# A change to a kernel

A Trainium2 kernel in Tile for eight cores. Each change is traced through the code before it is run; then its result is given, and at the end why.

## The inputs

From the reference program:

~~~python
D_MODEL = 1024
BATCH = 1
SEQ = 2048
DEPTH = 1
D_MIX = D_MODEL
D_CONV = D_MIX // 2
CONV_KERNEL = 31
D_GLA_V = D_MIX - D_CONV
D_GLA_K = D_GLA_V // 2
GLA_HEADS = 4
HEAD_K = D_GLA_K // GLA_HEADS
HEAD_V = D_GLA_V // GLA_HEADS
GATE_RANK = 16
GATE_TAU = 16.0
CHUNK = 64
D_FF = ((8 * D_MODEL + 3 * 256 - 1) // (3 * 256)) * 256
D_IN = 2 * D_CONV + 2 * D_GLA_K + 2 * D_GLA_V + GATE_RANK
EPS = 1e-6
kernel_name = "hybrid_conv_gla_adaln_block"
_drawn_inputs = setup_float32
def setup_float32(seed: int = 0) -> dict:
    key = jax.random.key(0)
    ks = jax.random.split(key, 20)
    f32 = jnp.float32
    def nrm(k, shape, scale):
        return jax.random.normal(k, shape, f32) * scale
    return {
        "x": nrm(ks[0], (BATCH, SEQ, D_MODEL), 1.0),
        "c": nrm(ks[1], (BATCH, D_MODEL), 1.0),
        "w_ada": nrm(ks[2], (DEPTH, D_MODEL, 6 * D_MODEL), D_MODEL ** -0.5),
        "b_ada": nrm(ks[3], (DEPTH, 6 * D_MODEL), 0.02),
        "g_mix": 1.0 + nrm(ks[4], (DEPTH, D_MODEL), 0.02),
        "w_in": nrm(ks[5], (DEPTH, D_MODEL, D_IN), D_MODEL ** -0.5),
        "conv_w": nrm(ks[6], (DEPTH, CONV_KERNEL, D_CONV), CONV_KERNEL ** -0.5),
        "conv_b": nrm(ks[7], (DEPTH, D_CONV), 0.02),
        "ln_g": 1.0 + nrm(ks[8], (DEPTH, D_CONV), 0.02),
        "ln_b": nrm(ks[9], (DEPTH, D_CONV), 0.02),
        "w_a2": nrm(ks[10], (DEPTH, GATE_RANK, D_GLA_K), GATE_RANK ** -0.5),
        "b_a2": nrm(ks[11], (DEPTH, D_GLA_K), 0.02),
        "gla_norm_g": 1.0 + nrm(ks[12], (DEPTH, HEAD_V), 0.02),
        "w_out": nrm(ks[13], (DEPTH, D_MIX, D_MODEL), D_MIX ** -0.5),
        "g_ffn": 1.0 + nrm(ks[14], (DEPTH, D_MODEL), 0.02),
        "w_ffn_in": nrm(ks[15], (DEPTH, D_MODEL, 2 * D_FF), D_MODEL ** -0.5),
        "w_ffn_out": nrm(ks[16], (DEPTH, D_FF, D_MODEL), D_FF ** -0.5),
        "w_ada_final": nrm(ks[17], (D_MODEL, 2 * D_MODEL), D_MODEL ** -0.5),
        "b_ada_final": nrm(ks[18], (2 * D_MODEL,), 0.02),
        "g_final": 1.0 + nrm(ks[19], (D_MODEL,), 0.02),
    }
def setup_float32(seed=0):
    import zlib
    import numpy as np
    out = dict(_drawn_inputs(seed))
    spreads = {}
    factors = {'g_mix': 4.868,
     'conv_b': 48.919,
     'ln_g': 64.0,
     'ln_b': 64.0,
     'b_a2': 8.0,
     'gla_norm_g': 8.0,
     'g_ffn': 15.584,
     'g_final': 9.499,
     'b_ada_final': 3.147}
    for name, (base, spread) in spreads.items():
        noise = np.random.default_rng([zlib.crc32(name.encode()), seed]).standard_normal(out[name].shape)
        drawn = base * np.exp(spread * noise) if base else spread * noise
        out[name] = __import__('jax').numpy.asarray(drawn.astype(out[name].dtype))
    for name, factor in factors.items():
        out[name] = (out[name] * factor).astype(out[name].dtype)
    return out
def setup_inputs():
    return {k: jnp.asarray(v).astype(jnp.bfloat16) for k, v in setup_float32(0).items()}
~~~

## The kernel

This version passes the check below. Parts that the changes do not touch are left out, as marked.

~~~python
import math
import ml_dtypes
import numpy as np
from concourse import bass, mybir
from concourse.libnrt import PhysicalAddress
from concourse.replica_groups import get_dma_mask_from_physical, logical_to_physical_core_id
F32 = mybir.dt.float32
BF = mybir.dt.bfloat16
I32 = mybir.dt.int32
ACT = mybir.ActivationFunctionType
ALU = mybir.AluOpType
ENG = mybir.EngineType
NR = 8
TOK = 256
D = 1024
KC = 8
HALO = 32
W = TOK + HALO
UW = W + 2
ZW = TOK + 28
DFF = 2816
NF = DFF // 128
EPS = 1e-6
O_CV, O_CG, O_Q, O_K, O_V, O_OG, O_A = 0, 512, 1024, 1280, 1536, 2048, 2560
CLAMP = 40.0 * 16.0
CORES = ("core_a", "core_b", "hbm")
SPLIT = 4
def input_shard_spec():
    return {
        "c": (None, CORES),
        "w_ada": (None, CORES, None),
        "w_ada_final": (CORES, None),
    }
def kernel(tc, ins, outs):
    nc = tc.nc
    G = [list(range(NR))]
# ... lines 37 to 40 left out
    cb_np[:, 256:288] = np.tile(np.eye(32), (4, 1))
# ... lines 42 to 53 left out
    V, S, P, PE, SP = nc.vector, nc.scalar, nc.gpsimd, nc.tensor, nc.sync
    def after(ins, dep):
        tc.add_manual_dep(ins.ins, dep.ins.name, mybir.DependencyInfo(mybir.DependencyClass.Sync, mybir.DependencyReason.DATA), reason="pace")
    def T(pool, shape, dt, name, **kw):
        return pool.tile(list(shape), dt, name=name, tag=kw.pop("tag", name), **kw)
# ... lines 59 to 63 left out
    ):
        def PS(shape, dt, tag, name):
            bufs = {"mm": 4, "tp": 2, "oo": 2}[tag]
            return ps.tile(list(shape), dt, name=name, tag=tag, bufs=bufs)
        def rsq(o, v, add, n):
            P.tensor_scalar(v, v, add, None, ALU.add)
            P.tensor_tensor(o, v, mhalf[:, 0:n], ALU.pow)
        bulk = []
        def load(o, i, deep=3, dep=None):
            d = SP.dma_start(out=o, in_=i)
            if dep is not None:
                after(d, dep)
            if len(bulk) >= deep:
                after(d, bulk[-deep])
            bulk.append(d)
        base_cm = tc.sbuf_pool(name="base", bufs=1)
# ... lines 80 to 82 left out
        V.memset(wina[:], 0.0)
        wada = [T(base, [128, 2048], BF, "wada%d" % i, tag="wada", bufs=3) for i in range(3)]
        cwz = T(base, [128, 16, 8], BF, "cwz")
        dgz = T(base, [128, 16, 8, 32], BF, "dgz")
        hT = T(base, [128, KC, W], BF, "hT")
        wa2 = T(base, [16, 256], BF, "wa2")
        gnb = T(base, [128, 128], BF, "gnb")
        evB = [T(cst, [36, 512], BF, "evB%d" % i) for i in range(3)]
        front_cm = tc.sbuf_pool(name="front", bufs=1)
        front = front_cm.__enter__()
        cstb = T(cst, [128, 804], BF, "cstb")
        ident, maskb, id32, sel4, selr = cstb[:, 0:128], cstb[:, 128:256], cstb[:, 256:288], cstb[0:36, 288:292], cstb[0:36, 292:804]
        ccol = T(cst, [128, 1], BF, "ccol")
        SP.dma_start(out=ccol[:], in_=ins["c"][0, :].unsqueeze(1))
        wadah = [wada[0][:].rearrange("p (j h c) -> p h j c", j=4, h=2)[:, h, :, :] for h in range(2)]
        wadav = [ins["w_ada"][0, :, 0:2048].rearrange("p (j h c) -> p h j c", j=4, h=2)[:, h, :, :] for h in range(2)]
        S.dma_start(out=wadah[0], in_=wadav[0])
        S.dma_start(out=ident, in_=cb_d[:, 0:128])
        pid = nc.sync.partition_id()
        xt = T(cst, [128, 2, D], BF, "xt")
        xh = T(front, [HALO, D], BF, "xh")
        xr = ins["x"][0, bass.ds(pid * TOK, TOK), :].rearrange("(b p) d -> p b d", p=128)
        SP.dma_start(out=xt[:, 0, :], in_=xr[:, 0, :])
        SP.dma_start(out=wadah[1], in_=wadav[1])
        SP.dma_start(out=xt[:, 1, :], in_=xr[:, 1, :])
# ... lines 108 to 117 left out
        S.activation(warm0[:], deps[:], ACT.Sqrt)
        SP.dma_start(out=prm[2:18, :], in_=ins["b_ada"][0, 0:2048].rearrange("(a b) -> a b", b=128))
        SP.dma_start(out=prm[18:26, :], in_=ins["g_mix"][0, :].rearrange("(a b) -> a b", b=128))
        SP.dma_start(out=prm[0:2, :], in_=ins["b_a2"][0, :].rearrange("(a b) -> a b", b=128))
        SP.dma_start(out=cstb[:, 128:804], in_=cb_d[:, 128:804])
        SP.dma_start(out=xh[:], in_=ins["x"][0, bass.ds((pid * TOK + (2048 - HALO)) % 2048, HALO), :])
        wv = ins["w_in"][0, :, :].rearrange("(k p) n -> p k n", p=128)
        def load_in(c0, c1, k0=0, k1=KC, dep=None):
            load(win[:, k0:k1, c0:c1], wv[:, k0:k1, c0:c1], dep=dep)
        load(wina[:, :, 0:16], wv[:, :, O_A: O_A + 16])
        rk = T(cst, [128, 16], F32, "rk")
        onesf = T(cst, [128, 256], F32, "onesf")
# ... lines 130 to 136 left out
        def mod_partial(w, name, dt, pool):
            p = PS([128, 512], F32, "mm", "pm_" + name)
            for j in range(4):
                PE.matmul(p[32 * j: 32 * j + 32, :], lhsT=cact[:], rhs=w[:, 512 * j: 512 * j + 512], start=True, stop=True, tile_position=(0, 32 * j))
            sb = T(pool, [128, 512], dt, "sm_" + name)
            return p, sb
        junk = T(front, [128, D], BF, "junk")
        junk2 = T(front, [128, D], BF, "junk2")
        rs = T(cst, [128, 3], F32, "rs")
        ssb = T(front, [128, 2], F32, "ssb")
        def x_half(b):
            V.tensor_tensor_reduce(junk2[:, 0:512], xt[:, b, 0:512], xt[:, b, 0:512], 1.0, D * EPS, ALU.mult, ALU.add, ss[:, 2 * b: 2 * b + 1])
            S.activation(junk[:, 0:512], xt[:, b, 512:1024], ACT.Square, accum_out=ssb[:, b:b + 1])
            S.activation(rs[:, 2 * b: 2 * b + 1], ssb[:, b:b + 1], ACT.Sqrt, bias=ss[:, 2 * b: 2 * b + 1])
# ... lines 151 to 153 left out
        def mod_a(h):
            for j in range(4):
                PE.matmul(pmA[32 * j: 32 * j + 32, 256 * h: 256 * h + 256], lhsT=cact[:], rhs=wadah[h][:, j, :], start=True, stop=True, tile_position=(0, 32 * j))
        def warm_up(n, w=512):
            p = PS([128, w], F32, "mm", "pwarm")
            for _ in range(n):
                PE.matmul(p[:], lhsT=onesm[:], rhs=wada[0][:, 0:w], start=True, stop=True)
        xn = T(front, [128, 2, D], BF, "xn")
        def x_norm(b):
            V.reciprocal(rs[:, 2 * b: 2 * b + 1], rs[:, 2 * b: 2 * b + 1])
            V.tensor_scalar(xn[:, b, :], xt[:, b, :], rs[:, 2 * b: 2 * b + 1], None, ALU.mult)
        mod_a(0)
        S.copy(smA[:, 0:256], pmA[:, 0:256])
# ... lines 167 to 169 left out
        smA_done = S.copy(smA[:, 256:512], pmA[:, 256:512])
        load_in(O_K, O_K + 256, dep=smA_done)
        SP.dma_start(out=wa2[:], in_=ins["w_a2"][0, :, :])
        load_in(O_V, O_V + 512, 0, 4)
        load_in(O_V, O_V + 512, 4, 8)
        with tc.collective(replica_groups=G, shared_outs=[evA[:]], sems=1) as cc:
            inc = cc.remote_dma_broadcast_einops(evA[:], smA[0:128:32, :], remote_sem=cc.sems[0], repeat="R p f -> S (R p) f")
            x_norm(0)
            x_half(1)
            S.activation(junk[0:HALO, :], xh[:], ACT.Square, accum_out=ss[0:HALO, 1:2])
            S.activation(rs[0:HALO, 1:2], ss[0:HALO, 1:2], ACT.Sqrt, bias=deps[0:HALO, :])
            cc.wait_inc(cc.sems[0], inc, acquire=[evA[:]])
        xnh = T(base, [HALO, D], BF, "xnh")
        prmT = T(cst, [128, 26], F32, "prmT")
        prm2T = T(cst, [128, 20], F32, "prm2T")
        cbT, lgT, lbT = (prm2T[:, a:a + 4] for a in (8, 12, 16))
        ba2T = prmT[:, 0:2]
        g32 = T(cst, [128, 16], F32, "g32")
        nb2 = T(cst, [128, 2], F32, "nb2")
        xT = [PS([128, 3, TOK], BF, "oo", "xT0"), PS([128, 3, TOK], BF, "oo", "xT1"), PS([128, 2, TOK], BF, "tp", "xT2")]
        def x_transpose(b):
            for k in range(KC):
                PE.transpose(xT[k // 3][:, k % 3, 128 * b: 128 * b + 128], xn[:, b, 128 * k: 128 * k + 128], ident)
        warm_up(2)
        x_transpose(0)
        pr0 = PS([128, 64], BF, "mm", "pr0")
        PE.transpose(pr0[:, 0:26], prm[:], ident[0:26, 0:26])
        x_norm(1)
        V.tensor_copy(prmT[:], pr0[:, 0:26])
        V.tensor_scalar(g32[:, 0:8], prmT[:, 18:26], 32.0, None, ALU.mult)
        mA = PS([128, 4, 4], F32, "mm", "mA")
        for cc_ in range(4):
            PE.matmul(mA[:, cc_, :], lhsT=evA[:, 128 * cc_: 128 * cc_ + 128], rhs=sel4[0:32, :], start=True, stop=True)
        mAs = T(cst, [128, 4, 4], F32, "mAs")
        V.tensor_tensor(mAs[:], mA[:].rearrange("p c j -> p j c"), prmT[:, 2:18].rearrange("p (j c) -> p j c", c=4), ALU.add)
        sh1 = mAs[:, 0:2, :].rearrange("p j c -> p (j c)")
        A1 = T(cst, [128, 8], F32, "A1")
        V.scalar_tensor_tensor(A1[:], mAs[:, 2:4, :].rearrange("p j c -> p (j c)"), 1.0, g32[:, 0:8], ALU.add, ALU.mult)
        warm_up(1)
        x_transpose(1)
        V.tensor_scalar(nb2[:], ba2T, -1.0, None, ALU.mult)
        KORD = (0, 3, 1, 4, 2, 5, 6, 7)
        for k in KORD:
            src = xT[k // 3][:, k % 3, :]
            if k // 3 != 1:
                V.tensor_scalar(hT[:, k, HALO:], src, A1[:, k:k + 1], sh1[:, k:k + 1], ALU.mult, ALU.add)
            else:
                S.activation(hT[:, k, HALO:], src, ACT.Identity, bias=sh1[:, k:k + 1], scale=A1[:, k:k + 1])
        V.reciprocal(rs[0:HALO, 1:2], rs[0:HALO, 1:2])
        V.tensor_scalar(xnh[:], xh[:], rs[0:HALO, 1:2], None, ALU.mult)
        def halo():
            xhT = PS([128, KC, HALO], BF, "tp", "xhT")
            for k in range(KC):
                PE.transpose(xhT[:, k, :], xnh[:, 128 * k: 128 * k + 128], ident[0:HALO, 0:HALO])
            return xhT
        def halo_evac(xhT):
            xhs = T(mid, [128, 2 * KC, HALO], F32, "xhs", tag="f2", bufs=2)[:, 0:KC, :]
            V.tensor_tensor(xhs, xhT[:], A1[:].unsqueeze(2).to_broadcast([128, KC, HALO]), ALU.mult)
            V.tensor_tensor(hT[:, :, 0:HALO], xhs, sh1.unsqueeze(2).to_broadcast([128, KC, HALO]), ALU.add)
        front_cm.__exit__(None, None, None)
        mid_cm = tc.sbuf_pool(name="mid", bufs=1)
        mid = mid_cm.__enter__()
        load_in(O_Q, O_Q + 256)
        prm2 = T(mid, [20, 128], BF, "prm2")
        cwr = T(mid, [128, 128], BF, "cwr2")
        P.memset(cwr[:], 0.0)
        SP.dma_start(out=cwr[0:124, :], in_=ins["conv_w"][0, :, :].rearrange("k (b c) -> (k b) c", c=128))
        SP.dma_start(out=prm2[0:8, :], in_=ins["g_ffn"][0, :].rearrange("(a b) -> a b", b=128))
        SP.dma_start(out=prm2[8:12, :], in_=ins["conv_b"][0, :].rearrange("(a b) -> a b", b=128))
        SP.dma_start(out=prm2[12:16, :], in_=ins["ln_g"][0, :].rearrange("(a b) -> a b", b=128))
        SP.dma_start(out=prm2[16:20, :], in_=ins["ln_b"][0, :].rearrange("(a b) -> a b", b=128))
        load(wada[1][:], ins["w_ada"][0, :, 2048:4096])
        load(wada[2][:], ins["w_ada"][0, :, 4096:6144])
        wada.append(T(base, [128, 2048], BF, "wada3", tag="wada", bufs=3))
        load(wada[3][:], ins["w_ada_final"][:, :])
        SP.dma_start(out=rk[:], in_=rank_d[bass.ds(pid, 1), :, :].rearrange("o p f -> p (o f)"))
        for h in range(2):
            load_in(O_CG + 256 * h, O_CG + 256 * h + 256)
            load_in(O_CV + 256 * h, O_CV + 256 * h + 256)
        for i in range(3):
            src = ins["b_ada_final"][:] if i == 2 else ins["b_ada"][0, 2048 * (i + 1): 2048 * (i + 2)]
            SP.dma_start(out=evB[i][32:36, :], in_=src.rearrange("(a b) -> a b", b=512))
        SP.dma_start(out=gnb[:], in_=ins["gla_norm_g"][0, :].partition_broadcast(128))
        load_in(O_OG, O_OG + 512, 0, 4)
        load_in(O_OG, O_OG + 512, 4, 8)
        gl = T(cst, [96, 512], BF, "gl")
        P.memset(gl[:], 0.0)
        wout = T(wgt, [128, KC, D], BF, "wout")
        wov = ins["w_out"][0, :, :].rearrange("(k p) n -> p k n", p=128)
        wfi = ins["w_ffn_in"][0, :, :].rearrange("(k p) n -> p k n", p=128)
        wg, wu = [], []
        def load_ffn(g, pool=wgt, tag="", bufs=3):
            a = T(pool, [128, KC, 256], BF, "wg%d" % g, tag="wg" + tag, bufs=bufs)
            b = T(pool, [128, KC, 256], BF, "wu%d" % g, tag="wu" + tag, bufs=bufs)
            load(a[:], wfi[:, :, g * 256: g * 256 + 256])
            load(b[:], wfi[:, :, DFF + g * 256: DFF + g * 256 + 256])
            wg.append(a)
            wu.append(b)
        def proj_T(col, m, n0, name):
            p = PS([128, W - n0], F32, "mm", name)
            for k in range(KC):
                PE.matmul(p[0:m, :], lhsT=win[:, k, col: col + m], rhs=hT[:, k, n0:], start=k == 0, stop=k == KC - 1)
            return p
        evG = T(mid, [128, NR, 260], BF, "evG")
        ccm = tc.collective(replica_groups=G, shared_outs=[evG[:]] + [e[0:32, :] for e in evB], sems=2)
        cc = ccm.__enter__()
        pa = PS([128, TOK], F32, "mm", "pa")
        pks = [PS([128, TOK], F32, "mm", "pk%d" % hp) for hp in range(2)]
        LAG = 2
        for i in range(KC + LAG):
            for p, m, col, j in ((pa, wina, 0, i), (pks[0], win, O_K, i - LAG), (pks[1], win, O_K + 128, i - LAG)):
                if 0 <= j < KC:
                    PE.matmul(p[:], lhsT=m[:, KORD[j], col: col + 128], rhs=hT[:, KORD[j], HALO:], start=j == 0, stop=j == KC - 1)
        aT = T(mid, [16, TOK], BF, "aT")
        S.copy(aT[:], pa[0:16, :])
        qs = T(mid, [128, 4, 128], BF, "qs")
        ks = T(mid, [128, 4, 128], BF, "ks")
        for hp in range(2):
            p = pks[hp]
            V.tensor_copy(ks[:, 2 * hp: 2 * hp + 2, :], p[:].rearrange("p (b t) -> p b t", b=2))
        zp = PS([128, 2, TOK], F32, "mm", "zp")
        for hp in range(2):
            PE.matmul(zp[:, hp, :], lhsT=wa2[:, 128 * hp: 128 * hp + 128], rhs=aT[:], start=True, stop=True)
        sp_ = T(mid, [128, 2, TOK], F32, "sp_")
        C = T(mid, [128, 4, 128], F32, "C")
        for hp in range(2):
            S.activation(sp_[:, hp, :], zp[:, hp, :], ACT.Softplus, bias=nb2[:, hp:hp + 1], scale=-1.0)
            V.tensor_tensor_scan(C[:, 2 * hp: 2 * hp + 2, :].rearrange("p a t -> p (a t)"), onesf[:], sp_[:, hp, :], 0.0, ALU.mult, ALU.add)
        warm = T(mid, [128, 1], F32, "warm")
        S.activation(warm[:], nb2[:, 0:1], ACT.Exp, scale=0.0)
        C4 = C[:].rearrange("p a (i t) -> p (a i) t", t=32)
        Cend = C[:].rearrange("p (h b) t -> p h b t", b=2)[:, :, :, 127]
        dU = T(mid, [128, 4, 128], F32, "dU", tag="f2", bufs=2)
        V.tensor_tensor(dU[:], C[:], C[:, :, 127:128].to_broadcast([128, 4, 128]), ALU.subtract)
        vv = T(mid, [128, 2, 512], BF, "vv")
        def proj_v(b):
            p = PS([128, 512], F32, "mm", "pv")
            for k in range(KC):
                PE.matmul(p[:], lhsT=hT[:, k, HALO + 128 * b: HALO + 128 * b + 128], rhs=win[:, k, O_V: O_V + 512], start=k == 0, stop=k == KC - 1)
            S.copy(vv[:, b, :], p[:])
        def proj_q(hp):
            p = proj_T(O_Q + 128 * hp, 128, HALO, "pq")
            S.activation(qs[:, 2 * hp: 2 * hp + 2, :], p[:].rearrange("p (b t) -> p b t", b=2), ACT.Copy, scale=0.125)
# ... lines 313 to 326 left out
        P.memset(Bs[:, 0:4:2, 0:1], 0.0)
        P.tensor_copy(Bs[:, :, 1:4], C[:, :, 31:127:32])
        P.tensor_copy(Bs[:, 1:4:2, 0:1], C[:, 0:4:2, 127:128])
        dI = T(mid, [128, 16, 32], F32, "dI")
        P.tensor_tensor(dI[:], C4, Bs[:].rearrange("p a (i o) -> p (a i) o", o=1).to_broadcast([128, 16, 32]), ALU.subtract)
        dB = T(mid, [128, 4, 128], F32, "dB")
        P.tensor_tensor(dB[:], C[:], Bs[:, :, 0:1].to_broadcast([128, 4, 128]), ALU.subtract)
        dm = T(mid, [128, 16, 32], F32, "dm", tag="f2", bufs=2)
        V.tensor_tensor(dm[:], C4, C4[:, :, 15:16].to_broadcast([128, 16, 32]), ALU.subtract)
        V.tensor_scalar(dm[:], dm[:], CLAMP, -CLAMP, ALU.min, ALU.max)
        xhT = halo()
        halo_evac(xhT)
        proj_v(1)
        em = T(mid, [128, 4, 128], BF, "em", tag="e1", bufs=2)
        ep = T(mid, [128, 4, 128], BF, "ep", tag="e1", bufs=2)
        dmf = dm[:].rearrange("p (a i) t -> p a (i t)", a=4)
        S.activation(em[:], dmf, ACT.Exp, scale=-1.0 / 16.0)
        S.activation(ep[:], dmf, ACT.Exp, scale=1.0 / 16.0)
        proj_q(0)
        pr2 = PS([128, 256], BF, "tp", "pr2")
        PE.transpose(pr2[:, 0:20], prm2[:], ident[0:20, 0:20])
        PE.transpose(pr2[:, 128:256], cwr[:], ident)
        V.tensor_copy(prm2T[:], pr2[:, 0:20])
        V.tensor_scalar(g32[:, 8:16], prm2T[:, 0:8], 32.0, None, ALU.mult)
        cwT = T(mid, [128, 128], BF, "cwT")
        V.tensor_scalar(cwT[:], pr2[:, 128:256], 0.5, None, ALU.mult)
        cw4 = cwT[:].rearrange("p (j s b) -> p s b j", s=4, b=4)
        cz4 = cwz[:].rearrange("p (b q) j -> p q b j", q=4)
        for s_ in range(4):
            for q in range(4):
                P.tensor_copy(cz4[32 * s_: 32 * s_ + 32, q, :, :], cw4[32 * q: 32 * q + 32, s_, :, :])
        kUtp = PS([128, 4, 128], BF, "tp", "kUtp")
        for a in range(4):
            PE.transpose(kUtp[:, a, :], kU[:, a, :], ident)
        kUt = T(mid, [128, 4, 128], BF, "kUt")
        V.tensor_copy(kUt[:], kUtp[:])
        dK = T(mid, [128, 4, 192], F32, "dK")
        koff = {1: 0, 2: 32, 3: 96}
        for i in range(1, 4):
            V.tensor_tensor(dK[:, :, koff[i]: koff[i] + 32 * i], C[:, :, 0: 32 * i], Bs[:, :, i:i + 1].to_broadcast([128, 4, 32 * i]), ALU.subtract)
        proj_q(1)
        smB, smB_done = [], []
        def mod_b(i):
            p, sb = mod_partial(wada[1 + i], "B%d" % i, BF, mid)
            smB_done.append(V.tensor_copy(sb[:], p[:]) if i % 2 else S.copy(sb[:], p[:]))
            smB.append(sb)
        Up = PS([128, 4, 128], F32, "oo", "Up")
        for hp in range(2):
            for b in range(2):
                for h2 in range(2):
                    hd = 2 * hp + h2
                    PE.matmul(Up[64 * h2: 64 * h2 + 64, 2 * hp + b, :], lhsT=kUt[:, 2 * hp + b, 64 * h2: 64 * h2 + 64], rhs=vv[:, b, 128 * hd: 128 * hd + 128], start=True, stop=True)
        mod_b(0)
        U0 = T(mid, [128, 2, 128], F32, "U0")
        V.tensor_copy(U0[:], Up[:].rearrange("p (h b) e -> p h b e", b=2)[:, :, 0, :])
        for hp in range(2):
            V.scalar_tensor_tensor(pay[:, 128 * hp: 128 * hp + 128], U0[:, hp, :], De[:, hp, 1:2], Up[:, 2 * hp + 1, :], ALU.mult, ALU.add)
        inc = cc.remote_dma_broadcast_einops(evG[:], pay[:], remote_sem=cc.sems[0], repeat="R p f -> S p R f")
        mod_b(1)
        mod_b(2)
        incb = 0
        for e, sb in zip(evB, smB):
            incb += cc.remote_dma_broadcast_einops(e[0:32, :], sb[0:128:32, :], remote_sem=cc.sems[1], repeat="R p f -> S (R p) f")
        def taps(eng, g0, n):
            eng.tensor_tensor(dgz[:, g0: g0 + n, :, :].rearrange("p g j c -> p (g j) c"), id32.unsqueeze(1).to_broadcast([128, 8 * n, 32]), cwz[:, g0: g0 + n, :].rearrange("p g j -> p (g j)").unsqueeze(2).to_broadcast([128, 8 * n, 32]), ALU.mult)
        ud = [nc.dram_tensor("ud%d" % h, [128, 2 * UW], BF, kind="Internal").ap() for h in range(2)]
        u = T(mid, [128, 4, UW], BF, "u")
        V.memset(u[:, :, W:UW], 0.0)
        Z = T(mid, [128, 16, ZW], BF, "Z")
        Z4 = Z[:].rearrange("p (b q) t -> p q b t", q=4)
        def conv_in(cb):
            pg = proj_T(O_CG + 128 * cb, 128, 0, "pcg")
            pc = proj_T(O_CV + 128 * cb, 128, 0, "pcv")
            tg = T(mid, [128, W], F32, "tg", bufs=2)
            S.activation(tg[:], pg[:], ACT.Tanh, scale=0.5)
            V.scalar_tensor_tensor(u[:, cb, 0:W], tg[:], 1.0, pc[:], ALU.add, ALU.mult)
        def z_out(h):
            V.tensor_scalar(u[:, 2 * h: 2 * h + 2, 0:HALO], u[:, 2 * h: 2 * h + 2, 0:HALO], rk[:, 8:9], None, ALU.mult)
            SP.dma_start(out=ud[h].rearrange("p (b t) -> p b t", b=2), in_=u[:, 2 * h: 2 * h + 2, :])
        def z_in(h):
            uv = ud[h].rearrange("(q c) (b t) -> c q b t", q=4, b=2)
            for s_ in range(4):
                SP.dma_start(out=Z[32 * s_: 32 * s_ + 32, 8 * h: 8 * h + 8, :].rearrange("c (b q) t -> c b q t", q=4), in_=uv[:, :, :, 2 + s_: 2 + s_ + ZW].rearrange("c q b t -> c b q t"))
        At = [T(mid, [128, 4, 128], BF, "At%d" % h2) for h2 in range(2)]
        for h2 in range(2):
            P.memset(At[h2][:], 0.0)
        Sb = T(mid, [128, 2, 2, 2, 128], BF, "Sb")
        P.memset(Sb[:], 0.0)
        qd = T(mid, [128, 4, 128], BF, "qd")
        kd = T(mid, [128, 4, 128], BF, "kd")
        qI = T(mid, [128, 4, 128], BF, "qI")
        qB = T(mid, [128, 4, 128], BF, "qB")
        eK = T(mid, [128, 4, 192], BF, "eK")
        kI = T(mid, [128, 4, 192], BF, "kI")
        V.tensor_tensor(qd[:], qs[:], em[:], ALU.mult)
        V.tensor_tensor(kd[:], ks[:], ep[:], ALU.mult)
        taps(P, 0, 4)
        cc.wait_inc(cc.sems[0], inc, acquire=[evG[:]])
        cc.wait_inc(cc.sems[1], incb, acquire=[e[0:32, :] for e in evB])
        ccm.__exit__(None, None, None)
        def load_wout(k, dep=None):
            load(wout[:, k:k + 2, :], wov[:, k:k + 2, :], dep=dep)
        conv_in(0)
        eI = T(mid, [128, 4, 128], BF, "eI", tag="e1", bufs=2)
        S.activation(eI[:], dI[:].rearrange("p (a i) t -> p a (i t)", a=4), ACT.Exp, scale=-1.0 / 16.0)
        S.activation(eK[:], dK[:], ACT.Exp, scale=1.0 / 16.0)
        V.tensor_tensor(qI[:], qs[:], eI[:], ALU.mult)
        for i in range(1, 4):
            V.tensor_tensor(kI[:, :, koff[i]: koff[i] + 32 * i], ks[:, :, 0: 32 * i], eK[:, :, koff[i]: koff[i] + 32 * i], ALU.mult)
        conv_in(1)
        z_out(0)
        load_wout(4)
        eB = T(mid, [128, 4, 128], BF, "eB", tag="e1", bufs=2)
        S.activation(eB[:], dB[:], ACT.Exp, scale=-1.0 / 16.0)
        V.tensor_tensor(qB[:], qs[:], eB[:], ALU.mult)
        Ctot = T(mid, [128, NR, 2], F32, "Ctot")
        V.tensor_tensor(Ctot[:], evG[:, :, 256:258], evG[:, :, 258:260], ALU.add)
        Tm = T(mid, [128, 2, 8], F32, "Tm")
        V.tensor_tensor(Tm[:].rearrange("p h r -> p r h"), Ctot[:], rk[:, 0:8].unsqueeze(2).to_broadcast([128, 8, 2]), ALU.mult)
        Pm = T(mid, [128, 2, 8], F32, "Pm")
        for hp in range(2):
            V.tensor_tensor_scan(Pm[:, hp, :], onesf[:, 0:8], Tm[:, hp, :], 0.0, ALU.mult, ALU.add)
        V.tensor_tensor(Tm[:], Pm[:], Pm[:, :, 7:8].to_broadcast([128, 2, 8]), ALU.subtract)
        Wr = T(mid, [128, 2, 8], F32, "Wr")
        S.activation(Wr[:], Tm[:], ACT.Exp, scale=1.0 / 16.0)
        taps(P, 4, 3)
        taps(P, 7, 3)
        conv_in(2)
        Wm = T(mid, [128, 8, 2], BF, "Wm")
        V.tensor_tensor(Wm[:].rearrange("p r h -> p h r"), Wr[:], rk[:, 0:8].unsqueeze(1).to_broadcast([128, 2, 8]), ALU.mult)
        taps(P, 10, 3)
        taps(P, 13, 3)
        V.tensor_scalar(gnb[:], gnb[:], math.sqrt(128.0), None, ALU.mult)
        prw = PS([96, 512], F32, "tp", "prw")
        for i in range(3):
            PE.matmul(prw[32 * i: 32 * i + 32, :], lhsT=selr[:, 0:512:16], rhs=evB[i][:], start=True, stop=True, tile_position=(0, 32 * i))
        rowf = T(cst, [96, 512], F32, "rowf")
        rowb = T(cst, [96, 512], BF, "rowb")
        rowg = T(cst, [96, 512], BF, "rowg")
        rowd = nc.dram_tensor("rowd", [4, D], BF, kind="Internal").ap()
        S.copy(rowb[:], prw[:])
        S.activation(rowf[64:96, :], prw[64:96, :], ACT.Copy, bias=32.0, scale=32.0)
        def row_store(i, src, r):
            SP.dma_start(out=rowd[i, :].rearrange("(a b) -> a b", b=512), in_=src[r: r + 16: 8, :])
        gt1 = T(cst, [128, D], BF, "gt1")
        row_store(0, rowb, 0)
        def rows_g():
            P.tensor_tensor(rowg[64:96, :], rowf[64:96, :], gl[64:96, :], ALU.mult)
        z_in(0)
        conv_in(3)
        z_out(1)
        SP.dma_start(out=gt1[:], in_=rowd[0, :].partition_broadcast(128))
        load(wout[:, 6:7, :], wov[:, 6:7, :])
        z_in(1)
        load(wout[:, 7:8, :], wov[:, 7:8, :])
        load_wout(0)
        load_wout(2)
        load_ffn(0)
        SP.dma_start(out=gl[80:96:8, :], in_=ins["g_final"][:].rearrange("(a b) -> a b", b=512))
        row_store(1, rowb, 48)
        row_store(2, rowb, 64)
        load_ffn(1)
        load_ffn(2)
        gt2 = T(cst, [128, D], BF, "gt2")
        SP.dma_start(out=gt2[:], in_=rowd[1, :].partition_broadcast(128))
        sg = T(mid, [128, 2, 512], BF, "sg")
        og_s = T(mid, [128, 2, 512], BF, "og_s", tag="dK")
        pog = {}
        def out_gate(b, k0=0, k1=KC):
            if not k0:
                pog[b] = PS([128, 512], F32, "mm", "pog")
            p = pog[b]
            for k in range(k0, k1):
                PE.matmul(p[:], lhsT=hT[:, k, HALO + 128 * b: HALO + 128 * b + 128], rhs=win[:, k, O_OG: O_OG + 512], start=k == 0, stop=k == KC - 1)
            if k1 < KC:
                return
            S.activation(og_s[:, b, :], p[:], ACT.Silu)
            if not b:
                gate_g(b)
        def gate_g(b):
            P.tensor_tensor(sg[:, b, :].rearrange("p (h e) -> p h e", e=128), og_s[:, b, :].rearrange("p (h e) -> p h e", e=128), gnb[:].unsqueeze(1).to_broadcast([128, 4, 128]), ALU.mult)
        mB = PS([128, 2, 4, 4], F32, "tp", "mB")
        for i in range(2):
            for cc_ in range(4):
                PE.matmul(mB[:, i, cc_, :], lhsT=evB[i][:, 128 * cc_: 128 * cc_ + 128], rhs=sel4, start=True, stop=True)
        mBs = T(cst, [128, 2, 4, 4], F32, "mBs")
        A2 = T(cst, [128, 8], F32, "A2")
        sh2 = mBs[:, 0, 2:4, :].rearrange("p j c -> p (j c)")
        V.tensor_copy(mBs[:], mB[:].rearrange("p i c j -> p i j c"))
        V.scalar_tensor_tensor(A2[:], mBs[:, 1, 0:2, :].rearrange("p j c -> p (j c)"), 1.0, g32[:, 8:16], ALU.add, ALU.mult)
        def fold(k, eng=P):
            eng.tensor_tensor(wout[:, k, :], wout[:, k, :], gt1[:], ALU.mult)
        S32 = T(mid, [128, 2, 128], F32, "S32")
        def s32(r):
            for hp in range(2):
                L = evG[:, r, 128 * hp: 128 * hp + 128]
                if r:
                    V.scalar_tensor_tensor(S32[:, hp, :], L, Wm[:, r, hp:hp + 1], S32[:, hp, :], ALU.mult, ALU.add)
                else:
                    V.tensor_scalar(S32[:, hp, :], L, Wm[:, r, hp:hp + 1], None, ALU.mult)
        for r in range(4):
            s32(r)
        fold(4)
        out_gate(0)
        osum = T(mid, [128, 2, 4], F32, "osum")
        orr = T(mid, [128, 2, 4], F32, "orr")
        yg = T(mid, [128, 2, 512], BF, "yg", tag="C")
        yT = T(cst, [128, KC, TOK], BF, "yT")
        o = [PS([128, 512], F32, "oo", "o%d" % b) for b in range(2)]
        sc = [PS([128, 4, 128], F32, "mm", "sc%d" % h2) for h2 in range(2)]
        for a in range(4):
            for i in range(4):
                c0 = 32 * i
                for h2 in range(2):
                    r0 = 64 * h2
                    PE.matmul(sc[h2][c0: c0 + 32, a, c0: c0 + 32], lhsT=kd[r0: r0 + 64, a, c0: c0 + 32], rhs=qd[r0: r0 + 64, a, c0: c0 + 32], start=True, stop=True, tile_position=(r0, c0))
        for i in range(1, 4):
            for a in range(4):
                c0 = 32 * i
                for h2 in range(2):
                    r0 = 64 * h2
                    PE.matmul(sc[h2][0: c0, a, c0: c0 + 32], lhsT=kI[r0: r0 + 64, a, koff[i]: koff[i] + c0], rhs=qI[r0: r0 + 64, a, c0: c0 + 32], start=True, stop=True, tile_position=(r0, 0))
        for h2 in range(2):
            for i in range(4):
                c0, n = 32 * i, 32 * i + 32
                V.tensor_tensor(At[h2][0:n, :, c0: c0 + 32], sc[h2][0:n, :, c0: c0 + 32], maskb[0:n, c0: c0 + 32].unsqueeze(1).to_broadcast([n, 4, 32]), ALU.mult)
        for r in range(4, 7):
            s32(r)
        def state(h2):
            r = slice(64 * h2, 64 * h2 + 64)
            S.copy(Sb[r, 0, :, h2, :], S32[r, :, :])
            for hp in range(2):
                V.scalar_tensor_tensor(Sb[r, 1, hp, h2, :], S32[r, hp, :], De[r, hp, 0:1], U0[r, hp, :], ALU.mult, ALU.add)
        def gla_norm(b):
            for hd in range(4):
                V.scalar_tensor_tensor(yg[:, b, 128 * hd: 128 * hd + 128], o[b][:, 128 * hd: 128 * hd + 128], orr[:, b, hd:hd + 1], sg[:, b, 128 * hd: 128 * hd + 128], ALU.mult, ALU.mult)
        tpy = {}
        def gla_tp(b):
            tpy[b] = PS([128, 4, 128], BF, "tp", "tpy")
            for hd in range(4):
                PE.transpose(tpy[b][:, hd, :], yg[:, b, 128 * hd: 128 * hd + 128], ident)
        def gla_copy(b):
            (V.tensor_copy if b else S.copy)(yT[:, 4:8, 128 * b: 128 * b + 128], tpy[b][:])
        uc = T(mid, [128, 2, 4, 128], BF, "uc", tag="sp_")
        dc = T(mid, [128, 2, 4, 128], BF, "dc", tag="dI")
        d2 = T(mid, [128, 2, 4, 128], BF, "d2", tag="dB")
        lr = T(mid, [128, 2], F32, "lr")
        lv = T(mid, [128, 2], F32, "lv")
        def conv(b, cb):
            p = PS([128, 128], F32, "mm", "pcv2")
            for j in range(8):
                for q in range(4):
                    PE.matmul(p[32 * q: 32 * q + 32, :], lhsT=dgz[:, 4 * cb + q, j, :], rhs=Z[:, 4 * cb + q, 128 * b + 4 * j: 128 * b + 4 * j + 128], start=j == 0, stop=j == 7, tile_position=(0, 32 * q))
            S.activation(uc[:, b, cb, :], p[:], ACT.Identity, bias=cbT[:, cb:cb + 1])
        def gla_inter(b):
            for hp in range(2):
                PE.matmul(o[b][:, 256 * hp: 256 * hp + 256], lhsT=qB[:, 2 * hp + b, :], rhs=Sb[:, b, hp, :, :].rearrange("p h e -> p (h e)"), start=False, stop=hp == 1)
            for hd in range(4):
                oj = T(mid, [128, 128], BF, "oj", bufs=2)
                S.activation(oj[:], o[b][:, 128 * hd: 128 * hd + 128], ACT.Square, accum_out=osum[:, b, hd:hd + 1])
            rsq(orr[:, b, :], osum[:, b, :], 128.0 * EPS, 4)
        pmean, pr_ = [], []
        def ln_mean(b):
            p = PS([128, 128], F32, "mm", "pmean")
            for cb in range(4):
                PE.matmul(p[:], lhsT=onesm[:], rhs=uc[:, b, cb, :], start=cb == 0, stop=cb == 3)
            pmean.append(p)
        def ln_diff(b):
            p = pmean[b]
            V.tensor_tensor(dc[:, b, :, :], uc[:, b, :, :], p[:].unsqueeze(1).to_broadcast([128, 4, 128]), ALU.subtract)
            S.activation(d2[:, b, :, :], dc[:, b, :, :], ACT.Square)
        def ln_var(b):
            p = PS([128, 1], F32, "mm", "pvar")
            for cb in range(4):
                PE.matmul(p[:], lhsT=d2[:, b, cb, :], rhs=onesm[:, 0:1], start=cb == 0, stop=cb == 3)
            V.tensor_scalar(lv[:, b:b + 1], p[:], EPS, None, ALU.add)
            P.tensor_tensor(lr[:, b:b + 1], lv[:, b:b + 1], mhalf[:, 0:1], ALU.pow)
        def ln_out(b):
            p = PS([128, 128], F32, "mm", "prs")
            dgr = T(mid, [128, 128], F32, "dgr", bufs=2)
            V.tensor_scalar(dgr[:], ident, lr[:, b:b + 1], None, ALU.mult)
            PE.matmul(p[:], lhsT=onesf[:, 0:128], rhs=dgr[:], start=True, stop=True)
            pr_.append(p)
        def ln_act(b):
            p = pr_[b]
            tn = PS([128, 4, 128], F32, "oo", "tn")
            V.tensor_tensor(tn[:], dc[:, b, :, :], p[:].unsqueeze(1).to_broadcast([128, 4, 128]), ALU.mult)
            for cb in range(4):
                S.activation(yT[:, cb, 128 * b: 128 * b + 128], tn[:, cb, :], ACT.Silu, bias=lbT[:, cb:cb + 1], scale=lgT[:, cb:cb + 1])
        pm = {}
        def mix(b, k0, *hh, ks=range(4)):
            for h in hh or range(2):
                if k0:
                    pm[b, h] = PS([128, 512], F32, "mm", "pmix")
                for k in (k0 + i for i in ks):
                    PE.matmul(pm[b, h][:], lhsT=yT[:, k, 128 * b: 128 * b + 128], rhs=wout[:, k, 512 * h: 512 * h + 512], start=k == 4, stop=k == 3)
        for b in range(2):
            conv(b, 0)
# ... lines 625 to 630 left out
        fold(5, V)
        out_gate(1, 0, 4)
        gla_inter(0)
        conv(0, 2)
# ... lines 635 to 640 left out
        gla_norm(0)
        out_gate(1, 4, 8)
        conv(1, 2)
        ln_var(0)
# ... lines 645 to 663 left out
        def resid(b, h):
            hs = slice(512 * h, 512 * h + 512)
            V.tensor_tensor(x2[:, b, hs], pm[b, h][:], xt[:, b, hs], ALU.add)
        def resid_sq(b, h, dve=False):
            hs = slice(512 * h, 512 * h + 512)
            jk = T(cst, [128, 512], BF, "jk", bufs=2)
            if dve:
                V.tensor_tensor_reduce(jk[:], x2[:, b, hs], x2[:, b, hs], 1.0, 0.0, ALU.mult, ALU.add, ss2[:, b, h:h + 1])
            else:
                S.activation(jk[:], x2[:, b, hs], ACT.Square, accum_out=ss2[:, b, h:h + 1])
# ... lines 674 to 683 left out
        mix(1, 4)
        mid_cm.__exit__(None, None, None)
        base_cm.__exit__(None, None, None)
        late_cm = tc.sbuf_pool(name="late", bufs=1, reuse_waits="tile")
        late = late_cm.__enter__()
# ... lines 689 to 691 left out
        wfoB = T(late, [128, 8, D], BF, "wfoB")
        wfov = ins["w_ffn_out"][0, :, :].rearrange("(k p) n -> p k n", p=128)
        def wrow(r, n):
            return wfoA[:, r:r + n, :] if r < 14 else wfoB[:, r - 14: r - 14 + n, :]
        def load_out(a, b):
            for r in range(a, b, 2):
                load(wrow(r, 2), wfov[:, r:r + 2, :])
        load_out(0, 6)
        h2T = T(late, [128, KC, TOK], BF, "h2T")
# ... lines 701 to 703 left out
        def norm2a(b):
            V.tensor_scalar(v2[:, b:b + 1], ss2[:, b, 0:1], ss2[:, b, 1:2], D * EPS, ALU.add, ALU.add)
            P.tensor_tensor(r2[:, b:b + 1], v2[:, b:b + 1], mhalf[:, 0:1], ALU.pow)
            V.tensor_scalar(hn[b][:, 0:512], x2[:, b, 0:512], r2[:, b:b + 1], None, ALU.mult)
            if b:
                V.tensor_scalar(hn[b][:, 512:1024], x2[:, b, 512:1024], r2[:, b:b + 1], None, ALU.mult)
            else:
                S.activation(hn[b][:, 512:1024], x2[:, b, 512:1024], ACT.Copy, scale=r2[:, b:b + 1])
        KORD2 = (0, 5, 1, 6, 2, 7, 3, 4)
        def norm2b(b):
            tph = [PS([128, 5, 128], BF, "tp", "tph%d" % i) for i in range(2)]
            for k in range(KC):
                PE.transpose(tph[k // 5][:, k % 5, :], hn[b][:, 128 * k: 128 * k + 128], ident)
            for k in KORD2:
                src, dst = tph[k // 5][:, k % 5, :], h2T[:, k, 128 * b: 128 * b + 128]
                if k < 5:
                    V.tensor_scalar(dst, src, A2[:, k:k + 1], sh2[:, k:k + 1], ALU.mult, ALU.add)
                else:
                    S.activation(dst, src, ACT.Identity, bias=sh2[:, k:k + 1], scale=A2[:, k:k + 1])
        at = T(late, [128, NF, TOK], BF, "at")
        def ffn(f, t0, t1):
            g, c0, n = f // 2, 128 * (f % 2), t1 - t0
            pg = PS([128, n], F32, "mm", "pg")
            pu = PS([128, n], F32, "mm", "pu")
            for i, k in enumerate(KORD2):
                PE.matmul(pg[:], lhsT=wg[g][:, k, c0: c0 + 128], rhs=h2T[:, k, t0:t1], start=i == 0, stop=i == KC - 1)
            for k in range(KC):
                PE.matmul(pu[:], lhsT=wu[g][:, k, c0: c0 + 128], rhs=h2T[:, k, t0:t1], start=k == 0, stop=k == KC - 1)
            sl = T(late, [128, TOK], F32, "sl", bufs=3)
            S.activation(sl[:, 0:n], pg[:], ACT.Silu)
            V.tensor_tensor(at[:, f, t0:t1], sl[:, 0:n], pu[:], ALU.mult)
# ... lines 735 to 765 left out
        PIECES = ((0, 64), (64, 64), (128, 64), (192, 32), (224, 32))
# ... lines 767 to 774 left out
        for nq in (2, 4):
# ... lines 776 to 778 left out
            for i, dst in ((3, gfs[nq]), (2, shs[nq])):
                for q in range(nq):
                    SP.dma_start(out=dst[n * q: n * q + n, :], in_=rowd[i, w * q: w * q + w].partition_broadcast(n))
        rsel = {2: T(late, [128, 128], F32, "rsel2"), 4: T(late, [128, 128], F32, "rsel4")}
        def last_layouts():
            for i in range(2):
                P.tensor_tensor(rsel[2][:, 64 * i: 64 * i + 64], ident[:, 0:64], ident[:, 64:128], ALU.add)
            P.tensor_copy(rsel[4][:].rearrange("p (a c) -> p a c", c=32), id32.unsqueeze(1).to_broadcast([128, 4, 32]))
# ... lines 787 to 792 left out
        lands = [T(late, [128, NR, 8 * n], BF, "land%d" % i) if n == 64 else T(late, [128, NR, 256], BF, "land%d" % i, tag="wgx" if i == 3 else "wux", bufs=3) for i, (_, n) in enumerate(PIECES)]
        def send(cc, i, src):
            for arm in tc.SwitchCoreId([ENG.Pool], n=128):
                me = arm.logical % NR
                if me:
                    dst = PhysicalAddress.from_phys(logical_to_physical_core_id(arm.logical - me, arm.node_id_4), node_id=arm.node_id_4)
                    cc.remote_dma(lands[i][:, me, :], src, remote_sem=cc.sems[i], pid=dst.pnc, routing_id=dst.rid, dma_engine_mask=get_dma_mask_from_physical(arm.pa.phys, dst.phys))
        def store(cc):
            for arm in tc.SwitchCoreId([ENG.Pool, ENG.SP], n=128):
                if arm.logical % NR:
# ... lines 803 to 807 left out
                for i, (t0, n) in enumerate(PIECES):
                    land, w = lands[i], 8 * n
                    cc.wait_inc(cc.sems[i], tot, acquire=[land[:, 1:, :]])
                    for q in range(128 // n):
                        SP.dma_start(out=out[0, :, q * w: q * w + w].rearrange("(r t) d -> t r d", r=NR)[t0: t0 + n, :, :], in_=land[n * q: n * q + n, :, :])
        r3 = {}
        def finish_piece(i):
            nq = 128 // PIECES[i][1]
            r3[i] = T(late, [128, 1], F32, "r3_%d" % i)
            pss = PS([128, 1], F32, "tp", "pss")
            PE.matmul(pss[:], lhsT=rsel[nq][:], rhs=ss3[i][:], start=True, stop=True)
            S.activation(r3[i][:], pss[:], ACT.Sqrt, bias=deps[:])
            V.reciprocal(r3[i][:], r3[i][:])
        def send_piece(cc, i):
            nq = 128 // PIECES[i][1]
            yo = lands[i][:, 0, :]
            V.scalar_tensor_tensor(yo, xres[i][:], r3[i][:], shs[nq][:], ALU.mult, ALU.add)
            send(cc, i, yo)
        ss3 = [T(late, [128, 1], F32, "ss3_%d" % i) for i in range(len(PIECES))]
        with tc.collective(replica_groups=G, shared_outs=[l[:, 1:, :] for l in lands], sems=len(PIECES)) as cc:
            cc.wait_entry_barrier(synchronizes=[l[:, 1:, :] for l in lands])
            for i, (t0, n) in enumerate(PIECES):
                w, nq = 8 * n, 128 // n
                x3 = xres[i]
                p = PS([128, w], F32, "mm", "pfo")
                for f in range(NF):
                    for q in range(nq):
                        PE.matmul(p[n * q: n * q + n, :], lhsT=at[:, f, t0: t0 + n], rhs=wrow(f, 1)[:, 0, w * q: w * q + w], start=f == 0, stop=f == NF - 1, tile_position=(0, n * q))
                    if i and f == (6 if n == 64 else 10):
                        finish_piece(i - 1)
                        if i < len(PIECES) - 1:
                            send_piece(cc, i - 1)
                V.tensor_tensor(x3[:], p[:], x3[:], ALU.add)
                if i == len(PIECES) - 1:
                    send_piece(cc, i - 1)
                jk = T(cst, [128, 512], BF, "jk", bufs=2)
                S.activation(jk[:, 0:w], x3[:], ACT.Square, accum_out=ss3[i][:])
                V.tensor_tensor(x3[:], x3[:], gfs[nq][:], ALU.mult)
            finish_piece(len(PIECES) - 1)
            send_piece(cc, len(PIECES) - 1)
            store(cc)
        late_cm.__exit__(None, None, None)
~~~

## The check

Each version is built for the chip and then run in the instruction-level simulator with its race detector on. The run must end, and the outputs must be finite and agree with the reference within bounds. A version can fail by a data race, a semaphore race, a deadlock, NaN or inf, wrong values, a read of memory that it has not written, or a refusal by the build. The simulator fills memory that was never written with NaN and refuses most reads of bytes that still belong to an earlier tile. Tile gives a tile its slot at its first write; tiles of one tag take their slots in the order in which the code first writes them, while other ready work may be reordered; a deadlock over slots is found when the kernel is built. The race detector takes semaphore waits and drains, with what follows from them, as order. Queue order serves between TensorE's matmuls and transposes, except in the row-tile case below; on another engine it does not order a compute instruction's write after an earlier compute instruction's read, whatever the distance. It also counts as data races, when nothing orders them, two engines on one PSUM bank and 32-partition quadrant, reads included; two matmuls from different row tiles of one tiling mode into one bank and quadrant; and two Pool instructions in which different Q7 cores both read or both write the same 16 partitions, the cores being counted from each operand's start partition. A wait on an engine's compute instruction covers its earlier compute instructions. Most reads of SBUF or PSUM bytes last written under another tensor's name are refused, padding included.

## Change 1, to the kernel above

~~~diff
--- before.py
+++ after.py
@@ -230,6 +230,10 @@
         mid_cm = tc.sbuf_pool(name="mid", bufs=1)
         mid = mid_cm.__enter__()
         load_in(O_Q, O_Q + 256)
+        def load_conv(h):
+            load_in(O_CG + 256 * h, O_CG + 256 * h + 256)
+            load_in(O_CV + 256 * h, O_CV + 256 * h + 256)
+        load_conv(0)
         prm2 = T(mid, [20, 128], BF, "prm2")
         cwr = T(mid, [128, 128], BF, "cwr2")
         P.memset(cwr[:], 0.0)
@@ -238,20 +242,17 @@
         SP.dma_start(out=prm2[8:12, :], in_=ins["conv_b"][0, :].rearrange("(a b) -> a b", b=128))
         SP.dma_start(out=prm2[12:16, :], in_=ins["ln_g"][0, :].rearrange("(a b) -> a b", b=128))
         SP.dma_start(out=prm2[16:20, :], in_=ins["ln_b"][0, :].rearrange("(a b) -> a b", b=128))
-        load(wada[1][:], ins["w_ada"][0, :, 2048:4096])
+        load(wada[1][:], ins["w_ada"][0, :, 2048:4096], deep=4)
         load(wada[2][:], ins["w_ada"][0, :, 4096:6144])
         wada.append(T(base, [128, 2048], BF, "wada3", tag="wada", bufs=3))
         load(wada[3][:], ins["w_ada_final"][:, :])
         SP.dma_start(out=rk[:], in_=rank_d[bass.ds(pid, 1), :, :].rearrange("o p f -> p (o f)"))
-        for h in range(2):
-            load_in(O_CG + 256 * h, O_CG + 256 * h + 256)
-            load_in(O_CV + 256 * h, O_CV + 256 * h + 256)
+        load_conv(1)
         for i in range(3):
             src = ins["b_ada_final"][:] if i == 2 else ins["b_ada"][0, 2048 * (i + 1): 2048 * (i + 2)]
             SP.dma_start(out=evB[i][32:36, :], in_=src.rearrange("(a b) -> a b", b=512))
         SP.dma_start(out=gnb[:], in_=ins["gla_norm_g"][0, :].partition_broadcast(128))
         load_in(O_OG, O_OG + 512, 0, 4)
-        load_in(O_OG, O_OG + 512, 4, 8)
         gl = T(cst, [96, 512], BF, "gl")
         P.memset(gl[:], 0.0)
         wout = T(wgt, [128, KC, D], BF, "wout")
@@ -376,17 +377,11 @@
                 for h2 in range(2):
                     hd = 2 * hp + h2
                     PE.matmul(Up[64 * h2: 64 * h2 + 64, 2 * hp + b, :], lhsT=kUt[:, 2 * hp + b, 64 * h2: 64 * h2 + 64], rhs=vv[:, b, 128 * hd: 128 * hd + 128], start=True, stop=True)
-        mod_b(0)
         U0 = T(mid, [128, 2, 128], F32, "U0")
         V.tensor_copy(U0[:], Up[:].rearrange("p (h b) e -> p h b e", b=2)[:, :, 0, :])
         for hp in range(2):
             V.scalar_tensor_tensor(pay[:, 128 * hp: 128 * hp + 128], U0[:, hp, :], De[:, hp, 1:2], Up[:, 2 * hp + 1, :], ALU.mult, ALU.add)
         inc = cc.remote_dma_broadcast_einops(evG[:], pay[:], remote_sem=cc.sems[0], repeat="R p f -> S p R f")
-        mod_b(1)
-        mod_b(2)
-        incb = 0
-        for e, sb in zip(evB, smB):
-            incb += cc.remote_dma_broadcast_einops(e[0:32, :], sb[0:128:32, :], remote_sem=cc.sems[1], repeat="R p f -> S (R p) f")
         def taps(eng, g0, n):
             eng.tensor_tensor(dgz[:, g0: g0 + n, :, :].rearrange("p g j c -> p (g j) c"), id32.unsqueeze(1).to_broadcast([128, 8 * n, 32]), cwz[:, g0: g0 + n, :].rearrange("p g j -> p (g j)").unsqueeze(2).to_broadcast([128, 8 * n, 32]), ALU.mult)
         ud = [nc.dram_tensor("ud%d" % h, [128, 2 * UW], BF, kind="Internal").ap() for h in range(2)]
@@ -420,13 +415,19 @@
         kI = T(mid, [128, 4, 192], BF, "kI")
         V.tensor_tensor(qd[:], qs[:], em[:], ALU.mult)
         V.tensor_tensor(kd[:], ks[:], ep[:], ALU.mult)
+        def load_wout(k, dep=None):
+            load(wout[:, k:k + 2, :], wov[:, k:k + 2, :], dep=dep)
+        conv_in(0)
+        mod_b(0)
+        mod_b(1)
+        mod_b(2)
+        incb = 0
+        for e, sb in zip(evB, smB):
+            incb += cc.remote_dma_broadcast_einops(e[0:32, :], sb[0:128:32, :], remote_sem=cc.sems[1], repeat="R p f -> S (R p) f")
         taps(P, 0, 4)
         cc.wait_inc(cc.sems[0], inc, acquire=[evG[:]])
         cc.wait_inc(cc.sems[1], incb, acquire=[e[0:32, :] for e in evB])
         ccm.__exit__(None, None, None)
-        def load_wout(k, dep=None):
-            load(wout[:, k:k + 2, :], wov[:, k:k + 2, :], dep=dep)
-        conv_in(0)
         eI = T(mid, [128, 4, 128], BF, "eI", tag="e1", bufs=2)
         S.activation(eI[:], dI[:].rearrange("p (a i) t -> p a (i t)", a=4), ACT.Exp, scale=-1.0 / 16.0)
         S.activation(eK[:], dK[:], ACT.Exp, scale=1.0 / 16.0)
@@ -435,7 +436,8 @@
             V.tensor_tensor(kI[:, :, koff[i]: koff[i] + 32 * i], ks[:, :, 0: 32 * i], eK[:, :, koff[i]: koff[i] + 32 * i], ALU.mult)
         conv_in(1)
         z_out(0)
-        load_wout(4)
+        load_in(O_OG, O_OG + 512, 4, 8)
+        z_in(0)
         eB = T(mid, [128, 4, 128], BF, "eB", tag="e1", bufs=2)
         S.activation(eB[:], dB[:], ACT.Exp, scale=-1.0 / 16.0)
         V.tensor_tensor(qB[:], qs[:], eB[:], ALU.mult)
@@ -457,6 +459,8 @@
         taps(P, 10, 3)
         taps(P, 13, 3)
         V.tensor_scalar(gnb[:], gnb[:], math.sqrt(128.0), None, ALU.mult)
+        conv_in(3)
+        z_out(1)
         prw = PS([96, 512], F32, "tp", "prw")
         for i in range(3):
             PE.matmul(prw[32 * i: 32 * i + 32, :], lhsT=selr[:, 0:512:16], rhs=evB[i][:], start=True, stop=True, tile_position=(0, 32 * i))
@@ -472,13 +476,9 @@
         row_store(0, rowb, 0)
         def rows_g():
             P.tensor_tensor(rowg[64:96, :], rowf[64:96, :], gl[64:96, :], ALU.mult)
-        z_in(0)
-        conv_in(3)
-        z_out(1)
-        SP.dma_start(out=gt1[:], in_=rowd[0, :].partition_broadcast(128))
-        load(wout[:, 6:7, :], wov[:, 6:7, :])
+        load_wout(4)
         z_in(1)
-        load(wout[:, 7:8, :], wov[:, 7:8, :])
+        load_wout(6)
         load_wout(0)
         load_wout(2)
         load_ffn(0)
@@ -526,8 +526,9 @@
                     V.tensor_scalar(S32[:, hp, :], L, Wm[:, r, hp:hp + 1], None, ALU.mult)
         for r in range(4):
             s32(r)
+        out_gate(0)
+        S.dma_start(out=gt1[:], in_=rowd[0, :].partition_broadcast(128))
         fold(4)
-        out_gate(0)
         osum = T(mid, [128, 2, 4], F32, "osum")
         orr = T(mid, [128, 2, 4], F32, "orr")
         yg = T(mid, [128, 2, 512], BF, "yg", tag="C")
~~~

### Trace

1. Hunks in order.
   - `load_conv(0)` now follows the `O_Q` load and fills `win` columns for CG/CV half 0.
   - `wada[1]` loads with `deep=4`; `load_conv(1)` replaces the old loop; the second `O_OG` load leaves.
   - `mod_b(0..2)` and the three `evB` broadcasts move after `kd`, behind `conv_in(0)`, still inside `ccm` (tag "mm", `sems[1]`).
   - `load_wout` and `conv_in(0)` move ahead of the waits.
   - After `z_out(0)` come `load_in(O_OG, .., 4, 8)` and `z_in(0)`; `load_wout(4)` leaves that place.
   - `conv_in(3)` and `z_out(1)` move ahead of `prw`.
   - `wout` loads become 4-5, `z_in(1)`, 6-7, 0-1, 2-3.
   - `gt1` is loaded from the ACT queue after `out_gate(0)`, and `fold(4)` follows it.

2. Does every `win` column still have a writer before its reader? For h=0, `load_conv(0)` writes CG 512:768 and CV 0:256. `conv_in(0)` reads 512:640 and 0:128; `conv_in(1)` reads 640:768 and 128:256. `load_conv(1)` writes CG 768:1024 and CV 256:512, which `conv_in(2)` and `conv_in(3)` read. `O_OG` k 0:4 is loaded early and k 4:8 after `z_out(0)`; `out_gate(0)` reads all eight much later. Every range is covered.

3. The bulk chain: `def load(o, i, deep=3, dep=None)` accepts `deep`. At `wada[1]` more than four entries exist, so `bulk[-4]` is valid. Each dependency points to an earlier DMA on SP, so no cycle arises. `wada3` needs a fourth "wada" tile in three slots; it takes the slot of `wada[0]`, whose printed readers (`mod_a`, `warm_up`) all precede it. `wada[1]` and `wada[2]` are written earlier into their own slots, so the late `mod_b` blocks no load.

4. `conv_in(0)` before the waits: it reads `hT[:, k, 0:]`, halo included, written by `halo_evac(xhT)` earlier. `u`, `tg` and the function are all defined above. It needs nothing from `evG` or `evB`, so the removed position after the waits carried no data dependency for it.

5. PSUM "mm", four slots: pcg, pcv, pm_B0, pm_B1, pm_B2. pcg is released by Tanh, pcv by the `u` write, and each pm by its copy. pm_B2 needs the first freed slot, released by ACT work waiting on nothing later. `mod_b` waits on the `wada` loads, which stand before any SP work needing `u`. Could the collective hang on this? Each core sends `evB` after its own local compute and waits afterwards on Pool; no remote wait precedes a send in the printed lines. Partly left out: the lines before `dI`, which do not hold the moved code.

6. Semaphores: `inc` belongs to `sems[0]`, `incb` starts at 0 and sums three broadcasts on `sems[1]`. Both waits come after both sends, within `ccm`. Broadcast targets are `e[0:32, :]`, while the bias DMA writes partitions 32:36, so the bytes are disjoint.

7. `z_in(0)` after `z_out(0)`, with only the `O_OG` load between: `ud[0]` is fed by `u[:, 0:2, :]`, with columns 0:288 from `conv_in(0)`/`(1)` and 288:290 from the memset. The last read column is 2+3+284=289 exclusive, within 290. Both DMAs sit on SP, and the Trainium skill's DMA page says that queue order does not order a read after a write; the completion semaphore must. Tile tracks this DRAM dependency and emits that wait, however near the two stand. The same holds for `z_out(1)` and `z_in(1)`.

8. `conv_in(3)` before `prw`: "mm" and "tp" are separate tags, and the "tp" order pr2, kUtp, prw, mB is kept.

9. `S.dma_start(out=gt1[:], ...)`: a plain copy, DRAM to SBUF with equal dtype, legal on HWDGE. Its source `rowd[0]` is written by `row_store(0, rowb, 0)` on SP, now a cross-queue dependency; Tile makes ACT wait on that DMA's semaphore. Can ACT block itself? The SP work up to that store needs Tanh, `rowb` and earlier loads, all earlier in ACT's code. No loop forms. The first reader of `gt1` is `fold(4)`, one line later; nothing printed reads it sooner.

10. Pool neighbours: `gate_g(0)` now comes before `fold(4)`. Both start at partition 0, so core k serves its own 16 partitions, and `sg` and `wout` do not overlap. `fold(4)` reads `wout[:, 4, :]`, written by `load_wout(4)`.

11. `wout` coverage: 4-5, 6-7, 0-1, 2-3 gives all eight rows. No tile is added, so space is unchanged.

12. No fault was found. The riskiest new access is the ACT load of `gt1` from `rowd[0]`, closed by the tracked dependency on `row_store(0, rowb, 0)`; next is `mod_b` beside `conv_in(0)`, closed by slots freed through local copies. The forecast is a pass.

Verdict before the run: it passes the check (chance of passing: 84 in 100).

### Result

The version passed the check.

## Why change 1 passed

A near version read memory that it had not written, or went out of bounds:

~~~text
concourse.bass_interp.WorkerFailure: Worker process crashed during simulation: 1 (exit code 1), 2 (exit code 1), 3 (exit code 1), 4 (exit code 1), 5 (exit code 1), 6 (exit code 1), 7 (exit code 1), 8 (exit code 1)
Worker 1 raised RuntimeError: Attempt to read data for sbuf tensor gt1_642 (id: 106) accessed memory that's uninitialized
(The other workers' errors are in this exception's `raised`, and on stderr.)
~~~

From that version to this one:

~~~diff
--- before.py
+++ after.py
@@ -527,7 +527,7 @@
         for r in range(4):
             s32(r)
-        fold(4)
         out_gate(0)
         S.dma_start(out=gt1[:], in_=rowd[0, :].partition_broadcast(128))
+        fold(4)
         osum = T(mid, [128, 2, 4], F32, "osum")
         orr = T(mid, [128, 2, 4], F32, "orr")
~~~

The easiest place to break was the new load of `gt1`. The old line on the SP queue, `SP.dma_start(out=gt1[:], in_=rowd[0, :].partition_broadcast(128))`, stood before every fold; the change deletes it and issues the load from the ACT queue after `out_gate(0)`. `fold(4)` multiplies `wout[:, 4, :]` by `gt1[:]`, so the only writer of `gt1` has to stand before it in the code.

The near version kept `fold(4)` in front of `out_gate(0)` and of `S.dma_start(out=gt1[:], ...)`. Tile derives read-after-write dependencies from the order in which the code traces accesses, so a fold traced before the load gets no edge from it and reads `gt1` with nothing written. That run's message names exactly this: a read of `gt1` that is "uninitialized". The two versions differ only in the place of `fold(4)`. Here it follows the load, Tile makes Pool wait for the DMA, and the load itself depends on `row_store(0, rowb, 0)`, whose line stands earlier. The message and the code's order together decide the case.

On a chip. No chip run of this version is shown, and a pass in the simulator leaves that open.

The trace in hindsight. The forecast was right. Step 9 decided it: the load of `gt1` precedes its first reader, `fold(4)`, "one line later". Step 12 named that load as the riskiest access, though it gave the source side, `row_store(0, rowb, 0)`, as the closing line; the place of `fold(4)` is what the near version shows to matter. Step 5's "waits afterwards on Pool" is false: `cc.wait_inc` here only declares the count and holds no engine, and this core's later accesses to the buffers in `acquire=`, `evG` and `evB`, wait for it. Its "no remote wait precedes a send in the printed lines" is too wide: the declared wait on `evA` stands before, and `pay` depends on it through `hT`. The conclusion stands, since none of the sends in `ccm` needs a count of `ccm` itself. The pass settles the doubts about slots of tag "mm" and about the moved broadcasts. Step 5 said that lines before `dI` were left out and drew nothing from them.

To carry over. When a load is moved later in a Tile kernel, find every reader of its tile and check that the load is still traced before the first one, since a reader traced earlier gets no dependency on it.
